# A change to a kernel

A Trainium2 kernel in raw Bass. Each change is traced through the code before it is run; then its result is given, and at the end why.

## The inputs

From the reference program:

~~~python
D_MODEL = 1024
BATCH = 1
SEQ = 1024
DEPTH = 1
DEC_BATCH = 8
DEC_SEQ = 8
PAST_LEN = 2048
PAGE_SIZE = 128
N_HEADS = 8
HEAD_DIM = 64
ATT_WIDTH = N_HEADS * HEAD_DIM
IDX_HEADS = 8
IDX_DIM = 64
TOPK_MAX = 256
Q_BLOCK = 128
HG_HEADS = 4
HG_DK = 128
HG_DV = 128
HG_QK_WIDTH = HG_HEADS * HG_DK
HG_WIDTH = HG_HEADS * HG_DV
HG_CHUNK = 64
PLE_DIM = 256
RMS_EPS = 1e-6
IN_SPLITS = (ATT_WIDTH, ATT_WIDTH, ATT_WIDTH, ATT_WIDTH, IDX_HEADS * IDX_DIM, IDX_DIM, IDX_HEADS, HG_QK_WIDTH, HG_QK_WIDTH, HG_WIDTH, HG_WIDTH, D_MODEL, D_MODEL)
N_IN = sum(IN_SPLITS)
kernel_name = "hybrid_dsa_hgrn2_gated_merge_step"
_drawn_inputs = setup_inputs
def setup_inputs(seed: int = 0) -> dict:
    key = jax.random.key(seed)
    ks = jax.random.split(key, 24)
    n_pages = PAST_LEN // PAGE_SIZE
    n_used = DEC_BATCH * n_pages
    n_phys = n_used + n_used // 4
    def nrm(k, shape, scale):
        return jax.random.normal(k, shape, jnp.float32) * scale
    perm = jax.random.permutation(ks[0], n_phys)
    page_table = perm[:n_used].reshape(DEC_BATCH, n_pages).astype(jnp.int32)
    lb_noise = nrm(ks[1], (DEPTH + 1, HG_QK_WIDTH), 0.3)
    hgrn_lb_logits = lb_noise.at[DEPTH].add(1.0)
    return {
        "x_prompt": nrm(ks[2], (BATCH, SEQ, D_MODEL), 1.0),
        "x_sample": nrm(ks[3], (DEC_BATCH, DEC_SEQ, D_MODEL), 1.0),
        "p_prompt": nrm(ks[4], (DEPTH, BATCH, SEQ, PLE_DIM), 1.0),
        "p_sample": nrm(ks[5], (DEPTH, DEC_BATCH, DEC_SEQ, PLE_DIM), 1.0),
        "cache_k": nrm(ks[6], (DEPTH, n_phys, PAGE_SIZE, N_HEADS, HEAD_DIM), 1.0),
        "cache_v": nrm(ks[7], (DEPTH, n_phys, PAGE_SIZE, N_HEADS, HEAD_DIM), 1.0),
        "cache_kidx": nrm(ks[8], (DEPTH, n_phys, PAGE_SIZE, IDX_DIM), 1.0),
        "state_hgrn": nrm(ks[9], (DEPTH, DEC_BATCH, HG_HEADS, HG_DK, HG_DV), 0.5),
        "page_table": page_table,
        "g_pre": 1.0 + nrm(ks[10], (DEPTH, D_MODEL), 0.05),
        "g_post": 1.0 + nrm(ks[11], (DEPTH, D_MODEL), 0.05),
        "w_in": nrm(ks[12], (DEPTH, D_MODEL, N_IN), D_MODEL ** -0.5),
        "hgrn_lb_logits": hgrn_lb_logits,
        "hgrn_norm_g": 1.0 + nrm(ks[13], (DEPTH, HG_DV), 0.05),
        "w_branch_a": nrm(ks[14], (DEPTH, ATT_WIDTH, D_MODEL), ATT_WIDTH ** -0.5),
        "w_branch_b": nrm(ks[15], (DEPTH, HG_WIDTH, D_MODEL), HG_WIDTH ** -0.5),
        "w_out": nrm(ks[16], (DEPTH, D_MODEL, D_MODEL), D_MODEL ** -0.5),
        "w_ple_gate": nrm(ks[17], (DEPTH, D_MODEL, D_MODEL), D_MODEL ** -0.5),
        "w_ple_proj": nrm(ks[18], (DEPTH, PLE_DIM, D_MODEL), PLE_DIM ** -0.5),
    }
def setup_inputs(seed=0):
    import zlib
    import numpy as np
    out = dict(_drawn_inputs(seed))
    spreads = {}
    factors = {}
    for name, (base, spread) in spreads.items():
        noise = np.random.default_rng([zlib.crc32(name.encode()), seed]).standard_normal(out[name].shape)
        drawn = base * np.exp(spread * noise) if base else spread * noise
        out[name] = jnp.asarray(drawn.astype(out[name].dtype))
    for name, factor in factors.items():
        out[name] = (out[name] * factor).astype(out[name].dtype)
    return out
~~~

## The kernel

This version passes the check below. Parts that the changes do not touch are left out, as marked.

~~~python
import concourse.bass as bass
from concourse import mybir
from contextlib import ExitStack
fp32 = mybir.dt.float32
bf16 = mybir.dt.bfloat16
f32r = mybir.dt.float32r
i32 = mybir.dt.int32
u8 = mybir.dt.uint8
ALU = mybir.AluOpType
ACT = mybir.ActivationFunctionType
AX = mybir.AxisListType
P = 128
D = 1024
# ... lines 14 to 19 stand in the diff
H, HD = 8, 64
AW = H * HD
HP = AW // P
TOPK = 256
FIRST_SEL = TOPK // P
HH = 4
PAST, PAGE = 2048, 128
NPG = PAST // PAGE
SK = PAST + NS
# ... lines 29 to 32 left out
WC = 256
# ... lines 34 to 41 left out
def hybrid_layer(nc, x_p, x_s, p_p, p_s, ck, cv, cki, st, pt, g_pre, g_post, w_in, lbl, hg_g, w_a, w_b, w_o,
                 w_pg, w_pp, y_p, y_s, k_p, v_p, ki_p, s_p, k_s, v_s, ki_s, s_s):
    with ExitStack() as ctx:
        WORDS = 53210
        base = -(-nc.sbuf_base // 64) * 64
        places = []
        def place_at(a, words):
            assert a + words <= WORDS, a + words
            pad = a % 8
            places.append(nc.alloc_sbuf_tensor_at(f"buf{len(places)}", [P, pad + words], fp32,
                                                  offset=base + 4 * (a - pad)))
            return places[-1][:, pad:pad + words]
        PS = ctx.enter_context(nc.psum_tensor("PS", [P, 8 * 512], fp32))
        top = [0]
        def take(words):
            a = top[0]
            top[0] += words
            return place_at(a, words)
        ident = take(128)
# ... lines 61 to 69 stand in the diff
        epst = take(1)
        hgg = take(1)
        lbl_t = take(8).rearrange("p (r h) -> p r h", r=2)
        lb = take(HH)
        omlb = take(HH)
        pt_sb = take(NPG * BS).bitcast(i32)
        ss = take(TILES)
        rs = take(TILES * 2)
        stat = take(5)
        neg_half = take(1)
        lm_f = take(P)
        def rounded(name, start, k, n):
            t = nc.alloc_sbuf_tensor_at(name, [P, k * n], f32r, offset=base + 4 * start)
            return t[:, :].rearrange("p (k n) -> p k n", k=k)
        take(-top[0] % 16)
# ... lines 85 to 87 left out
        Y = top[0]
# ... lines 89 to 96 left out
        Z = top[0]
# ... lines 98 to 118 left out
        NREL, NKC, NPI = 3, 4, 4
# ... lines 120 to 149 left out
        SI = max(qz_at + 4 * wide, ZS + n_isc + H * NQ)
        ki_new = rounded("ki_new", SI, 1, NS)[:, 0, :]
        xq = at(SI + NS)
        qiS = xq(HP * NS).rearrange("p (k t) -> p k t", k=HP)
        pgi = [xq(4 * 64).rearrange("p (g d) -> p g d", g=4) for _ in range(NPI)]
        xq = at(ZS + n_isc + SK + 7 * NJ)
        both = xq(2 * SK)
        junk, cums = both[:, 0:SK], both[:, SK:2 * SK]
        more = xq(SK // 2).bitcast(bf16)
        qT = at(Z)(HP * NT).rearrange("p (k t) -> p k t", k=HP)
        attT = qT
        assert HP * NT <= 5 * NT
        xq = at(ZS)
# ... lines 163 to 179 stand in the diff
        NKP = 8
        kpage = [xk(AW) for _ in range(2)] + near[:NKP - 2]
        vpage = near[NKP - 2:] + [xv(AW) for _ in range(4)]
        NVP = len(vpage)
        assert 4 * NKP <= 4 * NPG and NVP >= 8 and NVP % 2 == 0
        Qz = at(WORDS - HP * BS * 32)(HP * BS * 32).rearrange("p (k b h q) -> p k b h q", k=HP, b=BS, h=4)
        C = HH * P
        def four(a):
            return a.rearrange("p (h t) -> p h t", h=HH)
        dec, hv = KT, VN
# ... lines 190 to 192 left out
        xd = at(Y)
# ... lines 194 to 197 left out
        S = [four(xd(C)) for _ in range(2)]
# ... lines 199 to 223 left out
        UN = [xo(D) for _ in range(4)] + [xo2(D) for _ in range(4)] + [xp(D)]
# ... lines 225 to 275 left out
        for kind, mat in (("ya", w_a), ("yb", w_b)):
# ... lines 277 to 285 left out
        for kind, n in (("ga", HP), ("hg", HP), ("ma", KD), ("mb", KD), ("hq", HH), ("hk", HH), ("f", HH), ("hv", HH)):
# ... lines 287 to 306 left out
        for kind, x in tail_steps:
# ... lines 308 to 350 left out
        def bank(b, n=1):
            return PS[:, 512 * b:512 * (b + n)]
# ... lines 353 to 416 left out
        for x in range(NX):
# ... lines 418 to 420 left out
            mixed.append(("S", x, None))
# ... lines 422 to 427 left out
        mixed.append(("C", 4, None))
        dense(len(left) * n_mm)
        spread_at = mixed.index(("B", 0, None))
        idx_ring = {e[0:2]: r for r, e in enumerate([e for e in mixed if e[0] in "RITS"])}
# ... lines 432 to 452 stand in the diff
        n_smp = sum(e[0] not in "MX" for e in smp_plan)
        given = [0, 0]
        def some(share):
            given[0] += share
            while given[1] < len(smp_plan) and (sum(e[0] not in "MX" for e in smp_plan[:given[1] + 1])
                                                <= given[0] * n_smp / (8 * NM) or smp_plan[given[1]][0] in "MX"):
                plan.append(smp_plan[given[1]])
# ... lines 460 to 478 left out
        ring_no = {e: r for r, e in enumerate([e for e in plan if e[0] in "KSPOTA"])}
# ... lines 480 to 508 left out
        def sem(name):
            if name not in made:
                made[name] = ctx.enter_context(nc.semaphore(name))
            return made[name]
# ... lines 513 to 522 left out
        def ring_kept(e):
            return sem(f"ring2_kept_{keeper(e)}"), kept_no[e]
        def serial(eng):
            count = {}
            def run(ins, s_, wait=True):
                count[s_.name] = count.get(s_.name, 0) + 1
                ins.then_inc(s_, 1)
                if wait:
                    eng.wait_ge(s_, count[s_.name])
# ... lines 532 to 535 left out
            return bank({0: 7, 1: 6}.get(n, 1))
        def ring_bank(e):
            return bank(ring_bank_no[e])
        def ring_copy(eng, run, copy, e):
            kind, a, x = e
# ... lines 541 to 548 stand in the diff
                                            accum_out=smx[:, x:x + 1]), done)
            elif kind == "P":
                o = o.rearrange("p (j t) -> p j t", t=P)
                if x < n_pch - 1:
                    run(copy(PTs[x % PTC], o), done)
                else:
                    run(copy(PTs[x % PTC][0:NS, 0, :], o[0:NS, 0, :]), done)
            elif kind == "T":
                nj = min(4, att_steps[a][0] + 1 - 4 * x)
                run(copy(PTp[a % 2][:, 4 * x:4 * x + nj, :], o.rearrange("p (j t) -> p j t", t=P)[:, 0:nj, :]), done)
            elif kind == "A":
# ... lines 560 to 567 stand in the diff
        def idx_load(eng, x, own, name):
            if x >= NXT:
                return
            c, b = smp_x[x]
            if x >= NPI:
                eng.wait_ge(sem("ring_full"), idx_ring["T", x - NPI] + 1)
            for g in own[x % 2]:
                col = b * NPG + 4 * c + g
# ... lines 576 to 587 left out
        def _(sp):
# ... lines 589 to 658 left out
            for x in range(2):
                page_load(sp, kpage[x], ck, 0, x, sem(f"kpage_load{x}"))
            for n in (seg["qk"][1] - 1, seg["qk"][1] - 2):
                sp.wait_ge(*freed(n))
            store(k_p[0, 0].rearrange("(i p) h d -> p i (h d)", p=P), KN[:, 0:QT, :])
            store(k_s[0].rearrange("b t h d -> (b t) (h d)"), KN[0:NS, QT, :])
# ... lines 665 to 686 stand in the diff
            sp.wait_ge(sem("ring2_full"), len(ring_no))
            for h in range(HH):
                sp.dma_start(hvT[:, h, :], gates_d[slab["hv"] + h]).then_inc(sem("hg_value_rows"), 16)
            for b in range(2):
                sp.dma_start(S0[b], st[0, b].rearrange("h k v -> k h v")).then_inc(sem(f"state_load{b}"), 16)
            ngl = 0
            def gates_to(m):
                nonlocal ngl
                for g in range(ngl, min(m, len(back))):
                    if g >= NGL:
                        u = g - NGL + 1
                        sp.wait_ge(*((sem("att_gated"), u) if u <= HP else (sem("gate_used"), u - HP)))
# ... lines 699 to 722 left out
            def p_load(i):
                src = p_p[0, 0, P * i:P * i + P, :] if i < QT else p_s[0].rearrange("b t d -> (b t) d")
                sp.dma_start(ptile[i % NPT][0:rows_of(i), :], src).then_inc(sem(f"row_load{i % NPT}"), 16)
# ... lines 726 to 742 left out
            for c in range(D // WC):
                for i in range(TILES):
                    sp.wait_ge(sem("out_y"), TILES * c + i + 1)
                    r, w = rows_of(i), slice(WC * c, WC * c + WC)
                    dst = y_p[0, P * i:P * i + P, :] if i < QT else y_s.rearrange("b t d -> (b t) d")
# ... lines 748 to 752 left out
        def _(pool):
            run = serial(pool)
            s_ = sem("consts")
            run(nc.gpsimd.memset(ident, 0.0), s_)
            run(nc.gpsimd.affine_select(out=ident, in_=ident, compare_op=ALU.not_equal, fill=1.0, base=0,
                                        pattern=[[-1, P]], channel_multiplier=1), s_)
            run(nc.gpsimd.memset(epst, EPS), sem("first_consts"))
            ns = 0
            def split_to(m):
                nonlocal ns
                for u in range(ns, min(m, len(units))):
# ... lines 764 to 770 left out
                    for k in range(0, kc, step):
                        ks = slice(k, k + step)
                        run(nc.gpsimd.tensor_tensor(lo[:, ks], raw[:, ks], hi[:, ks].bitcast(fp32), ALU.subtract),
                            s_ if k + step < kc else sem("w_split"))
                ns = max(ns, m)
            split_to(2)
            run(nc.gpsimd.memset(ones, 1.0), s_)
            run(nc.gpsimd.memset(neg_half, -0.5), s_)
            def mask(view, tests):
                run(nc.gpsimd.memset(view, 1.0), s_)
                for base, cm, pattern in tests:
                    run(nc.gpsimd.affine_select(out=view, in_=view, compare_op=ALU.is_ge, fill=0.0, base=base,
                                                pattern=pattern, channel_multiplier=cm), s_)
            run(nc.gpsimd.memset(q_eq, 0.0), s_)
            for d in range(-7, 8):
# ... lines 786 to 804 stand in the diff
            for x in range(NPI):
                idx_load(pool, x, POOL_PAGES, "idx_pages_pool")
            for at_, (kind, x, part) in enumerate(mixed):
                if kind == "T":
# ... lines 809 to 816 left out
                elif kind == "I":
                    i = idx_steps[x][0]
                    if x + 1 == NI or idx_steps[x + 1][0] != i:
                        pool.wait_ge(sem("idx_summed"), x + 1)
                        v = isc_p[:, ioff[i] + P * i:ioff[i] + P * (i + 1)]
                        run(nc.gpsimd.affine_select(out=v, in_=v, compare_op=ALU.is_ge, fill=FLOOR, base=0,
                                                    pattern=[[-1, P]], channel_multiplier=1), sem("idx_masked"))
            pool.wait_ge(sem("idx_sample_kept"), 5)
            v = isc_s[0:NS, PAST:SK]
            run(nc.gpsimd.affine_select(out=v, in_=v, compare_op=ALU.is_ge, fill=FLOOR, base=0,
                                        pattern=[[-1, NS]], channel_multiplier=1), sem("idx_masked"))
            run(nc.gpsimd.affine_select(out=v.rearrange("p (b q) -> p b q", b=BS),
                                        in_=v.rearrange("p (b q) -> p b q", b=BS), compare_op=ALU.is_ge, fill=FLOOR,
                                        base=TS - 1, pattern=[[TS, BS], [0, TS]], channel_multiplier=-1),
                sem("idx_masked"))
            pool.wait_ge(sem("stored"), 16 * 2)
            for i in range(FIRST_SEL):
                v = mb_p[:, moff[i]:moff[i + 1]]
                run(nc.gpsimd.memset(v, 0.0), s_)
                run(nc.gpsimd.affine_select(out=v, in_=v, compare_op=ALU.is_ge, fill=-BIG, base=P * i,
                                            pattern=[[-1, P * (i + 1)]], channel_multiplier=1),
                    s_ if i < FIRST_SEL - 1 else sem("causal_bias"))
            n_silu = 0
            for g, (n, kind) in enumerate(kept_rows):
# ... lines 841 to 843 left out
                if kind in SILU:
                    pool.wait_ge(*freed(n))
                    run(nc.gpsimd.tensor_tensor(gb[g % NGB], gb[g % NGB], zt[n_silu % 2], ALU.mult), sem("gate_silu"))
                    n_silu += 1
            split_to(SPLIT)
            for l in range(LEVELS):
                half, blk = 1 << l, 2 << l
                m = lm_f.rearrange("p (n b) -> p n b", b=blk)
                run(nc.gpsimd.memset(lm_f, 0.0), s_)
                right = m[:, :, half:blk]
                run(nc.gpsimd.memset(right, 1.0), s_)
                nb = P // blk
                run(nc.gpsimd.affine_select(out=right, in_=right, compare_op=ALU.is_ge, fill=0.0, base=0,
                                            pattern=[[-blk, nb], [0, half]], channel_multiplier=1), s_)
                run(nc.gpsimd.affine_select(out=right, in_=right, compare_op=ALU.is_ge, fill=0.0, base=half - 1,
                                            pattern=[[blk, nb], [0, half]], channel_multiplier=-1), s_)
                for h in range(HH):
                    run(nc.gpsimd.tensor_copy(levelm[:, l, h, :], lm_f), s_)
# ... lines 862 to 872 stand in the diff
                    pool.wait_ge(sem("hg_decay"), l)
                for g in groups_at(l):
                    pool.wait_ge(sem("hg_pairs"), pair_no[l, groups[g][1] - 1] + 1)
                    kl = side(hk, g, l, False)
                    run(nc.gpsimd.tensor_tensor(kl, kl, decay(g, l, True), ALU.mult), sem("hg_keys"))
            for k in range(HP):
                pool.wait_ge(sem(f"gate_load{k % NGL}"), 16 * (k // NGL + 1))
                run(nc.gpsimd.tensor_tensor(attT[:, k, :], attT[:, k, :], gl[k % NGL], ALU.mult), sem("att_gated"))
            for k in range(HP):
                pool.wait_ge(sem("att_high"), k + 1)
                run(nc.gpsimd.tensor_tensor(att_lo[:, k, :], attT[:, k, :], att_hi[:, k, :].bitcast(fp32),
# ... lines 884 to 907 left out
        def _(pe):
            mm = nc.tensor.matmul
# ... lines 910 to 1004 left out
            def first_turns(r):
# ... lines 1006 to 1011 left out
                elif r == 2:
                    pe.wait_ge(sem("wis_ready"), 2)
                    o = ring()
                    tr(o[0:H, 0:NS], wis[0:NS, QT, :], ident[0:NS, 0:NS]).then_inc(sem("ring_full"), 1)
                else:
                    pe.wait_ge(sem("ring_free"), 3)
                    o = ring()
                    mm(o[0:NS, 0:NS], rep_h[0:H, :], wT[0:H, :], start=True, stop=True).then_inc(sem("ring_full"), 1)
            for kind, x, part in mixed:
# ... lines 1021 to 1053 left out
                elif kind == "W":
# ... lines 1055 to 1058 left out
                    pe.wait_ge(sem("smp_ring_free"), smp_no["S", x] + 1)
# ... lines 1060 to 1081 left out
            def scores_of_two(m):
# ... lines 1083 to 1086 left out
                for c in range(0, nk, 512):
                    w = min(512, nk - c)
                    if c:
                        for e in borrowed[m]:
                            pe.wait_ge(*ring_kept(e))
                    for e in range(2):
                        p0 = 64 * e
# ... lines 1094 to 1097 left out
            def ring2(e):
                if e in after_bias:
                    pe.wait_ge(sem("att_max"), after_bias[e])
                if before_in_bank[e]:
                    pe.wait_ge(*ring_kept(before_in_bank[e]))
                return ring_bank(e)
            pe.wait_ge(sem("topk_bias"), NJ)
            for e in plan:
# ... lines 1106 to 1108 left out
                elif kind == "T":
                    if x == 0:
                        pe.wait_ge(sem("att_normed"), b + 1)
                    o, i = ring2(e), att_steps[b][0]
                    for j in range(4 * x, min(4 * x + 4, i + 1)):
                        last = tr(o[:, P * (j - 4 * x):P * (j - 4 * x) + P], Pp[b % NPP][:, P * j:P * j + P], ident)
                    last.then_inc(sem("ring2_full"), 1)
                elif kind == "A":
                    for t_ in (turns(2 * b), turns(2 * b + 1)):
                        for t__ in t_:
                            pe.wait_ge(*ring_kept(t__))
                    o, (i, k) = ring2(e), att_pairs[b]
                    for j in range(i + 1):
                        for h in range(2):
                            last = mm(o[64 * h:64 * h + 64, 0:P], VN[:, j, HD * (2 * k + h):HD * (2 * k + h) + HD],
# ... lines 1124 to 1130 stand in the diff
                        last = tr(o[:, k, :], kpage[n % NKP][:, P * k:P * k + P], ident)
                    last.then_inc(sem("ring2_full"), 1)
# ... lines 1133 to 1147 stand in the diff
                elif kind == "P":
                    if x in (0, 2):
                        pe.wait_ge(sem("smp_exp"), 2 * b + 1 + x // 2)
                    o = ring2(e).rearrange("p (j t) -> p j t", t=P)
                    for j in range(4 * x, min(4 * x + 4, NPB)):
                        w = P if j < NPG else NS
# ... lines 1154 to 1175 stand in the diff
            def pairs(l, i):
                r, t = rows_of(i), slice(P * i, P * i + rows_of(i))
                n = pair_no[l, i]
                if n >= 3:
# ... lines 1180 to 1182 left out
                for h in range(HH):
                    if half >= 32:
                        for s0 in range(0, P, 2 * half):
                            s1, s2 = s0 + half, s0 + 2 * half
                            last = mm(o[s0:s1, h, s1:s2], hk[:, h, P * i + s0:P * i + s1], hq[:, h, P * i + s1:P * i + s2],
                                      start=True, stop=True, skip_group_check=True)
                    else:
                        last = mm(o[0:r, h, 0:r], hk[:, h, t], hq[:, h, t], start=True, stop=True)
# ... lines 1191 to 1221 left out
            def update(i):
# ... lines 1223 to 1225 left out
                u_ = four(bank(5 + i % 2))
# ... lines 1227 to 1239 left out
            def sample_state(b):
                pe.wait_ge(sem(f"state_load{b % 2}"), 16 * (b // 2 + 1))
                o = four(bank(0))
                for h in range(HH):
                    last = mm(o[:, h, TS * b:TS * b + TS], S0[b % 2][:, h, :],
                              hq[:, h, SEQ + TS * b:SEQ + TS * b + TS], start=False, stop=b == BS - 1,
                              skip_group_check=True)
# ... lines 1247 to 1251 left out
                u_ = four(bank(2 if b % 2 else 7))
# ... lines 1253 to 1285 left out
            pe.wait_ge(sem("att_split"), HP)
# ... lines 1287 to 1299 left out
            def done(last, n, u, s_):
                if n % TILES == TILES - 1:
                    last.then_inc(sem("unit_used"), 1)
                else:
                    last.then_inc(s_, 1)
# ... lines 1305 to 1315 left out
            def out_u(c, i, ks):
# ... lines 1317 to 1324 left out
                if final:
                    done(last, n, u, sem("u_full"))
# ... lines 1327 to 1383 left out
        def _(act):
# ... lines 1385 to 1427 left out
            def keep(n):
# ... lines 1429 to 1432 left out
                if layout == "T":
                    dst = {"q": qT}[kind]
# ... lines 1435 to 1438 left out
                dst = {"k": KN, "v": VN, "hv": hv}[kind]
# ... lines 1440 to 1452 left out
            run(A(ki_new, kiT[:, SEQ:NT], ACT.Copy), sem("ki_kept"))
            for kind, x, part in mixed:
# ... lines 1455 to 1462 left out
                elif kind == "R":
# ... lines 1464 to 1470 left out
                    elif x == 2:
                        run(A(wT[0:H, :], o[0:H, 0:NS], ACT.Copy), sem("ring_free"))
                    else:
                        run(A(Wm[0:NS, :], o[0:NS, 0:NS], ACT.Copy), sem("ring_free"))
                elif kind == "I":
# ... lines 1476 to 1480 left out
                    run(A(rel[x % NREL][:, 0:w], o[:, 0:w], ACT.Relu, scale=HD ** -0.5), sem("ring_free"))
# ... lines 1482 to 1536 left out
            for i in range(TILES):
# ... lines 1538 to 1540 left out
                run(A(KT[:, :, P * i:P * i + r], o[:, :, 0:r], ACT.Copy), sem("k_kept"))
# ... lines 1542 to 1563 left out
            def keep_keys(n, i):
# ... lines 1565 to 1568 left out
                dst = KdN[i % 2] if i < QT else KdS
                run(A(dst[0:r, :, :], four(kd_bank(n))[0:r, :, :], ACT.Copy), sem("hg_kd_kept"))
            keep_keys(0, QT)
            keep_keys(1, 0)
            for i in range(QT):
# ... lines 1574 to 1577 left out
                if 2 <= i < 2 + HP:
                    act.wait_ge(sem("att_gated"), i - 1)
                    run(A(att_hi[:, i - 2, :], attT[:, i - 2, :], ACT.Copy), sem("att_high"))
            act.wait_ge(sem("hg_sout"), 1)
            run(A(oT[:, :, SEQ:NT], four(bank(0))[:, :, 0:NS], ACT.Copy), sem("hg_last_kept"))
# ... lines 1583 to 1618 left out
            for c in range(4):
                for i in range(TILES):
                    n, r = TILES * c + i, rows_of(i)
                    act.wait_ge(*filled_out(n, UO, sem("u_full")))
                    u_ = UN[i][0:r, WC * c:WC * c + WC]
                    run(A(u_, bank(4 + n % 4)[0:r, 0:WC], ACT.Copy), sem("u_kept"))
# ... lines 1625 to 1642 left out
        def _(dve):
# ... lines 1644 to 1652 left out
            def norm_rows(i):
# ... lines 1654 to 1656 left out
                run(V.scalar_tensor_tensor(out=x_, in0=x_, scalar=rs[0:r, TILES + i:TILES + i + 1], in1=gpre[0:r, :],
                                           op0=ALU.mult, op1=ALU.mult), sem("x_normed"))
# ... lines 1659 to 1668 left out
            for kind, x in early:
# ... lines 1670 to 1678 left out
                if (kind, x) == ("J", 8):
                    dve.wait_ge(*job_kept(6))
                    run(V.tensor_copy(ki_hi[:, 0, :], kiT[:, 0:SEQ]), sem("ki_split"))
# ... lines 1682 to 1686 left out
            run(V.tensor_scalar(omlb, lb, -1.0, 1.0, ALU.mult, ALU.add), sem("omlb_ready"))
            dve.wait_ge(sem("consts_done"), 1)
            dve.wait_ge(sem("ring_free"), 2)
            run(V.tensor_scalar(wis[:, 0:QT, :], kiN[:, 0:QT, 64:KIW], H ** -0.5, None, ALU.mult), sem("wis_ready"))
            run(V.tensor_scalar(wis[0:NS, QT, :], kiN[0:NS, QT, 64:KIW], H ** -0.5, None, ALU.mult), sem("wis_ready"))
# ... lines 1692 to 1694 left out
            def spread():
# ... lines 1696 to 1698 left out
                for e in range(2):
                    own, other = slice(64 * e, 64 * e + 64), slice(64 - 64 * e, 128 - 64 * e)
                    src = qiS[own].rearrange("p k (b q) -> p k b q", b=BS)
# ... lines 1702 to 1712 left out
                src = Wm[0:NS, :].rearrange("p (b q) -> p b q", b=BS)
# ... lines 1714 to 1718 left out
            for kind, x, part in mixed:
                if kind == "B":
                    spread()
                elif kind == "I":
# ... lines 1723 to 1725 left out
                    dst = isc_p[:, ioff[i] + c:ioff[i] + c + w]
                    src = rel[x % NREL][:, 0:w]
                    if h == 0:
                        run(V.tensor_scalar(dst, src, wis[:, i, 0:1], None, ALU.mult), sem("idx_summed"))
# ... lines 1730 to 1767 left out
            def bias(j):
# ... lines 1769 to 1773 left out
                run(V.tensor_tensor_scan(cs, ones[0:r, 0:1].broadcast_to([r, w]), eq, 0.0, ALU.mult, ALU.add), ch)
                run(V.scalar_tensor_tensor(out=eq, in0=cs, scalar=RR[0:r, j:j + 1], in1=eq, op0=ALU.is_le,
                                           op1=ALU.mult), ch)
                run(V.scalar_tensor_tensor(out=eq, in0=v, scalar=t, in1=eq, op0=ALU.is_gt, op1=ALU.add), ch)
                i = FIRST_SEL + j
                dst = mb_p[:, moff[i]:moff[i + 1]] if i < QT else mb_s[0:NS, :]
                run(V.tensor_scalar(dst, eq, -1.0, BIG, ALU.add, ALU.mult), sem("topk_bias"))
# ... lines 1781 to 1783 left out
            for j in range(NJ):
                bias(j)
            for n in (seg["qk"][0] + 2, seg["qk"][0] + 3):
                dve.wait_ge(*freed(n))
# ... lines 1788 to 1795 stand in the diff
                kind, b, x = e
                if kind == "R":
                    i, p_ = att_steps[b][0], Pp[b % NPP]
                    nk = P * (i + 1)
                    dve.wait_ge(sem("att_scores"), b + 1)
                    if b >= NPP:
                        dve.wait_ge(sem("ring2_full"), ring_no[turns(b - NPP)[-1]] + 1)
# ... lines 1803 to 1805 left out
                elif kind == "N":
# ... lines 1807 to 1809 left out
                    p_ = Pp[b % NPP][:, 0:nk]
                    run(V.tensor_scalar(p_, p_, rinv[:, q:q + 1], None, ALU.mult), sem("att_normed"))
                elif (kind, x) == ("X", 0):
                    run(V.tensor_reduce(snm, smx[:, 0:5], AX.X, ALU.min), sem("smp_max"))
                elif kind == "M":
# ... lines 1815 to 1823 stand in the diff
                n = G[l + 1].shape[2]
                two = G[l][:, :, 0:2 * n].rearrange("p h (n two) -> p h n two", two=2)
                run(V.tensor_tensor(G[l + 1], two[:, :, :, 0], two[:, :, :, 1], ALU.mult), sem("hg_decay"))
            dve.wait_ge(sem("hg_decay_rows"), 16 * HH)
            decays(0)
            decays(1)
            dve.wait_ge(sem("ring2_full"), len(ring_no))
            run(V.memset(S[0], 0.0), sem("hg_state_zero"))
            def scale(l, g):
                if l == 0:
                    t = slice(*tokens(g))
                    run(V.tensor_tensor(hq[:, :, t], hq[:, :, t], dec[:, :, t], ALU.mult), sem("hg_q"))
                else:
                    q = side(hq, g, l - 1, True)
                    run(V.tensor_tensor(q, q, decay(g, l - 1, False), ALU.mult), sem("hg_q"))
# ... lines 1839 to 1870 left out
            for i in range(QT):
# ... lines 1872 to 1874 left out
                u_ = four(bank(5 + i % 2))
# ... lines 1876 to 1883 left out
                u_ = four(bank(2 if b % 2 else 7))
                for h in range(HH):
                    run(V.scalar_tensor_tensor(out=S1[b % 2][:, h, :], in0=S0[b % 2][:, h, :],
                                               scalar=G[3][:, h, SEQ // TS + b:SEQ // TS + b + 1], in1=u_[:, h, :],
                                               op0=ALU.mult, op1=ALU.add), ch if h < HH - 1 else sem("hg_sstate"))
                if b + 2 < BS:
                    values(b + 2)
            def norm(h):
# ... lines 1892 to 1896 left out
                run(V.tensor_tensor(oT[:, h, :], oT[:, h, :], gl[g % NGL], ALU.mult), sem("gated"))
                run(V.memset(stat[0:1, 1:2], 0.0), sem("gate_used"))
            def mix(m):
# ... lines 1900 to 1904 left out
                for j, (p_, d_) in enumerate(t_parts(n, mixT[:, blk, :] if kind == "ya" else mt)):
                    run(V.tensor_tensor(d_, p_, g_parts[j][1], ALU.mult), free_sem["dve", n % 2] if j else ch)
# ... lines 1907 to 1937 left out
            for i in range(TILES):
                r = rows_of(i)
                dve.wait_ge(sem("u_squares"), i + 1)
                run(V.tensor_reduce(gsum[0:r, i:i + 1], gss[0:r, 4 * i:4 * i + 4], AX.X, ALU.add), sem("out_mean"))
# ... lines 1942 to 1950 left out
            for c in range(4):
                for i in range(TILES):
                    n, r = TILES * c + i, rows_of(i)
                    dve.wait_ge(sem("out_sig"), n + 1)
                    s_, y = sgo[n % 2][0:r, :], UN[i][0:r, WC * c:WC * c + WC]
                    run(V.tensor_tensor(s_, bank(4 + n % 4)[0:r, WC:2 * WC], s_, ALU.mult), ch)
                    run(V.tensor_tensor(y, y, s_, ALU.add), sem("out_y"))
# ... lines 1958 to 1980 left out
~~~

## The check

Each version is built for the chip and then run in the instruction-level simulator with its race detector on. The run must end, and the outputs must be finite and agree with the reference within bounds. A version can fail by a data race, a semaphore race, a deadlock, NaN or inf, wrong values, a read of memory that it has not written, or a refusal by the build. The simulator fills memory that was never written with NaN and refuses most reads of bytes that still belong to an earlier tile.

## Change 1, to the kernel above

~~~diff
--- before.py
+++ after.py
@@ -14,6 +14,7 @@
 KD = D // P
 SEQ, BS, TS = 1024, 8, 8
 NS = BS * TS
+NPR = BS // 2
 NT = SEQ + NS
 QT = SEQ // P
 TILES = QT + 1
@@ -61,9 +62,9 @@
         ones = take(128)
         LEVELM = top[0]
         levelm = take(1024).bitcast(u8).rearrange("p (l h t) -> p l h t", l=8, h=HH)
-        head_of = take(P)
+        head_of = [take(P) for _ in range(2)]
         row_of = take(HP * TS)
-        sel_b = take(BS * P // 2).bitcast(bf16).rearrange("p (b k h q) -> p b k h q", b=BS, k=HP, h=4)
+        sel_b = take(NPR * P // 2).bitcast(bf16).rearrange("p (b k h q) -> p b k h q", b=NPR, k=HP, h=4)
         q_eq = take(64)
         rep_h = take(64)
         b_of = take(8)
@@ -163,17 +164,17 @@
         KT = xq(HP * NT).rearrange("p (k t) -> p k t", k=HP)
         VN = xq(TILES * AW).rearrange("p (i n) -> p i n", i=TILES)
         KN = VN
-        NPP, PTC = 3, 2
+        NPP, PTC, NKT = 3, 2, 3
         xf = at(Y)
         Pp = [xf(SEQ) for _ in range(NPP)]
         PTp = [xf(SEQ).rearrange("p (j t) -> p j t", t=P) for _ in range(2)]
-        KTb = [xf(HP * 512).rearrange("p (k t) -> p k t", k=HP) for _ in range(2)]
+        KTb = [xf(HP * 512).rearrange("p (k t) -> p k t", k=HP) for _ in range(NKT)]
         PTs = [xf(512).rearrange("p (j t) -> p j t", j=4) for _ in range(PTC)]
         Psm = xf(SK)
-        outm = xf(P)
+        outm = [xf(P) for _ in range(2)]
         mx, nm, rsum, rinv = [xf(4) for _ in range(4)]
         smx, srs, (snm, sri) = xf(8), xf(2), [xf(1) for _ in range(2)]
-        n_near = (Z - Y - 3 * SEQ - 2 * SEQ - 2 * HP * 512 - PTC * 512 - SK - P - 28) // AW
+        n_near = (Z - Y - 3 * SEQ - 2 * SEQ - NKT * HP * 512 - PTC * 512 - SK - 2 * P - 28) // AW
         near = [xf(AW) for _ in range(n_near)]
         NPB = NPG + 1
         xk, xv = at(Z + HP * NT), at(ZS + HP * NT + TILES * AW)
@@ -432,21 +433,31 @@
         RB = 4 + NI
         smp_no = {e: r - RB for e, r in idx_ring.items() if e[0] in "TS"}
         n_pch = (NPB + 3) // 4
+        halves = [(c, u) for c in range(NPG // 4) for u in range(2)]
+        page_at = [(2 * p + u, 4 * c + g) for p in range(NPR) for c, u in halves for g in range(4)]
+        page_no = {bg: n for n, bg in enumerate(page_at)}
         smp_plan = []
-        for b in range(BS + 1):
-            for c in range(n_pch):
-                if b < BS:
-                    for g in range(4 * c, min(4 * c + 4, NPG)):
-                        smp_plan += [("K", b, g)] + ([("X", b - 1, 1)] if b >= 1 and g == 1 else [])
-                if (b, c) == (BS, 0):
-                    smp_plan += [("X", b - 1, 1)]
-                if c == 0 and b >= 2:
-                    smp_plan += [("O", b - 2, 0)]
-                smp_plan += [("P", b - 1, c)] if b >= 1 else []
-                for x in ([c - 1] if c else []) + ([c] if c == n_pch - 1 else []):
-                    smp_plan += ([("S", b, x)] if b < BS else []) + ([("V", b - 1, x)] if b >= 1 else [])
-            smp_plan += ([("M", b - 1, 0)] if b >= 1 else []) + ([("X", b, 0)] if b < BS else [])
-        smp_plan += [("O", BS - 1, 0)]
+        for p in range(NPR + 1):
+            for j in range(len(halves) + 1):
+                if j < len(halves) and p < NPR:
+                    c, u = halves[j]
+                    for g in range(4 * c, 4 * c + 4):
+                        smp_plan += [("K", 2 * p + u, g)] + ([("X", p - 1, 1)] if p >= 1 and (j, g) == (0, 1) else [])
+                if (p, j) == (NPR, 0):
+                    smp_plan += [("X", p - 1, 1)]
+                if j == 0 and p >= 2:
+                    smp_plan += [("O", p - 2, 0)]
+                if j % 2 == 0 and p >= 1:
+                    smp_plan += [("P", p - 1, j // 2)]
+                if j % 2 == 0 and j and p < NPR:
+                    smp_plan += [("S", p, j // 2 - 1)] + ([("S", p, j // 2)] if j == len(halves) else [])
+                if j and p >= 1:
+                    c, u = halves[j - 1]
+                    smp_plan += [("V", 2 * (p - 1) + u, c)]
+                    if j == len(halves):
+                        smp_plan += [("V", 2 * (p - 1) + u_, n_pch - 1) for u_ in range(2)]
+            smp_plan += ([("M", p - 1, 0)] if p >= 1 else []) + ([("X", p, 0)] if p < NPR else [])
+        smp_plan += [("O", NPR - 1, 0)]
         def turns(n):
             return [("T", n, q) for q in range(att_steps[n][0] // 4 + 1)]
         plan = []
@@ -541,8 +552,8 @@
             o, done = ring_bank(e), ring_kept(e)[0]
             eng.wait_ge(sem("ring2_full"), ring_no[e] + 1)
             if kind == "K":
-                c = x // 4
-                run(copy(KTb[c % 2][:, :, P * (x % 4):P * (x % 4) + P], o.rearrange("p (k t) -> p k t", k=HP)), done)
+                c = page_no[a, x] // 4
+                run(copy(KTb[c % NKT][:, :, P * (x % 4):P * (x % 4) + P], o.rearrange("p (k t) -> p k t", k=HP)), done)
             elif kind == "S":
                 c, w = chunks_s[x]
                 run(nc.vector.tensor_scalar(Psm[:, c:c + w], o[:, 0:w], -1.0, HUGE, ALU.mult, ALU.min,
@@ -560,8 +571,8 @@
                 i, k = att_pairs[a]
                 run(copy(attT[:, k, P * i:P * i + P], o[:, 0:P]), done)
             else:
-                run(copy(attT[:, :, SEQ + TS * a:SEQ + TS * a + TS],
-                         o[:, 0:HP * TS].rearrange("p (k q) -> p k q", k=HP)), done)
+                run(copy(attT[:, :, SEQ + 2 * TS * a:SEQ + 2 * TS * (a + 1)].rearrange("p k (u q) -> p k u q", u=2),
+                         o[:, 0:2 * HP * TS].rearrange("p (u k q) -> p k u q", u=2, k=HP)), done)
         def page_load(eng, dst, cache, b, g, s_):
             r = eng.value_load(pt_sb[0:1, b * NPG + g:b * NPG + g + 1], min_val=0, max_val=cache.shape[1] - 1)
             eng.dma_start(dst, cache[0][bass.ds(r, 1), :, :, :].rearrange("a p h d -> p (a h d)")).then_inc(s_, 16)
@@ -665,22 +676,22 @@
             sp.wait_ge(sem("unit_used"), SPLIT)
             for kind, b, x in smp_plan:
                 if kind == "K":
-                    n = b * NPG + x
+                    n = page_no[b, x]
                     if n < 2:
                         continue
                     if n >= NKP:
-                        sp.wait_ge(sem("ring2_full"), ring_no["K", (n - NKP) // NPG, (n - NKP) % NPG] + 1)
+                        sp.wait_ge(sem("ring2_full"), ring_no[("K", *page_at[n - NKP])] + 1)
                     page_load(sp, kpage[n % NKP], ck, b, x, sem(f"kpage_load{n % NKP}"))
                     if n == NKP - 1:
                         for n_ in (seg["v"][1] - 1, seg["v"][1] - 2):
                             sp.wait_ge(*freed(n_))
                         store(v_p[0, 0].rearrange("(i p) h d -> p i (h d)", p=P), VN[:, 0:QT, :])
                         store(v_s[0].rearrange("b t h d -> (b t) (h d)"), VN[0:NS, QT, :])
-                if (kind, x) == ("S", 0) and b >= BS - HH:
-                    h = b - (BS - HH)
+                if kind == "S" and b >= 2 and x in (0, 2):
+                    h = 2 * (b - 2) + x // 2
                     sp.dma_start(hk[:, h, :], gates_d[slab["hk"] + h]).then_inc(sem("hg_rows"), 16)
                     sp.dma_start(hq[:, h, :], gates_d[slab["hq"] + h]).then_inc(sem("hg_rows"), 16)
-            sp.wait_ge(sem("ring2_full"), ring_no["S", BS - 1, n_pch - 1] + 1)
+            sp.wait_ge(sem("ring2_full"), ring_no["S", NPR - 1, n_pch - 1] + 1)
             for h in range(HH):
                 sp.wait_ge(sem("att_scores"), 2 * max(m + 1 for m in range(NM) if att_pairs[m][1] == h))
                 sp.dma_start(dec[:, h, :], gates_d[slab["f"] + h]).then_inc(sem("hg_decay_rows"), 16)
@@ -786,19 +797,20 @@
                 run(nc.gpsimd.affine_select(out=q_eq, in_=q_eq, compare_op=ALU.not_equal, fill=1.0, base=8 * d,
                                             pattern=[[-1, NS]], channel_multiplier=1), s_)
             for k in range(HP):
-                mask(head_of[32 * k:32 * k + 32].rearrange("p (h d) -> p h d", h=2),
-                     [(0, 1, [[-TS, 2], [0, HD]]), (TS - 1, -1, [[TS, 2], [0, HD]])])
+                for u in range(2):
+                    mask(head_of[u][32 * k:32 * k + 32].rearrange("p (h d) -> p h d", h=2),
+                         [(-2 * TS * u, 1, [[-TS, 2], [0, HD]]), (2 * TS * u + TS - 1, -1, [[TS, 2], [0, HD]])])
             run(nc.gpsimd.memset(row_of, 0.0), s_)
-            for h in range(2):
+            for h in range(4):
                 run(nc.gpsimd.affine_select(out=row_of, in_=row_of, compare_op=ALU.not_equal, fill=1.0,
                                             base=-TS * h, pattern=[[-32, HP], [-1, TS]], channel_multiplier=1), s_)
             mask(b_of[0:NS], [(0, 1, [[-8, BS]]), (7, -1, [[8, BS]])])
             mask(rep_h[0:H], [(0, -8, [[1, NS]]), (7, 8, [[-1, NS]])])
             run(nc.gpsimd.memset(sel_b[0:NS], 0.0), s_)
-            for h in range(2):
+            for h in range(4):
                 run(nc.gpsimd.affine_select(out=sel_b[0:NS, :, :, h, :], in_=sel_b[0:NS, :, :, h, :],
-                                            compare_op=ALU.not_equal, fill=1.0, base=0,
-                                            pattern=[[-TS, BS], [0, HP], [-1, TS]], channel_multiplier=1), s_)
+                                            compare_op=ALU.not_equal, fill=1.0, base=-TS * (h // 2),
+                                            pattern=[[-2 * TS, NPR], [0, HP], [-1, TS]], channel_multiplier=1), s_)
             run(nc.gpsimd.memset(stat[0:1, 4:5], 0.0), sem("consts_done"))
             split_to(seg_unit["gates"] + 1)
             pool.wait_ge(sem("small_load"), 16 * 4)
@@ -862,11 +874,11 @@
             run(nc.gpsimd.memset(stat[0:1, 4:5], 0.0), sem("halvings_done"))
             pool.wait_ge(sem("unit_used"), SPLIT)
             pool.wait_ge(sem("topk_bias"), NJ)
-            pool.wait_ge(sem("ring2_full"), ring_no["K", 0, 7] + 1)
+            pool.wait_ge(sem("ring2_full"), ring_no[("K", *page_at[7])] + 1)
             for n in range(BS * NPG):
                 if n >= NVP:
                     pool.wait_ge(sem("vpage_used"), n - NVP + 1)
-                page_load(pool, vpage[n % NVP], cv, n // NPG, n % NPG, sem(f"vpage_load{n % NVP // 2}"))
+                page_load(pool, vpage[n % NVP], cv, *page_at[n], sem(f"vpage_load{n % NVP // 2}"))
             pool.wait_ge(sem("hg_decay_rows"), 16 * HH)
             for l in range(LEVELS):
                 if l >= 1:
@@ -1124,7 +1136,7 @@
                                       PTp[h][:, j, :], start=j == 0, stop=j == i, skip_group_check=True)
                     last.then_inc(sem("ring2_full"), 1)
                 elif kind == "K":
-                    n = b * NPG + x
+                    n = page_no[b, x]
                     pe.wait_ge(sem(f"kpage_load{n % NKP}"), 16 * (n // NKP + 1))
                     o = ring2(e).rearrange("p (k t) -> p k t", k=HP)
                     for k in range(HP):
@@ -1133,15 +1145,17 @@
                 elif kind == "S":
                     c, w = chunks_s[x]
                     if x < 4:
-                        for g in range(4 * x + 2, 4 * x + 4):
-                            pe.wait_ge(*ring_kept(("K", b, g)))
+                        for u in range(2):
+                            for g in range(4 * x + 2, 4 * x + 4):
+                                pe.wait_ge(*ring_kept(("K", 2 * b + u, g)))
                     if b == 0 and x == 0:
                         pe.wait_ge(sem("queries_spread"), 1)
                     o = ring2(e)
-                    for k in range(HP):
-                        keys = KTb[x % 2][:, k, :] if x < 4 else KT[:, k, SEQ:NT]
-                        mm(o[32 * k:32 * k + 32, 0:w], Qz[:, k, b, :, :].rearrange("p h q -> p (h q)"), keys,
-                           start=True, stop=False, skip_group_check=True)
+                    for u in range(2):
+                        for k in range(HP):
+                            keys = KTb[page_no[2 * b + u, 4 * x] // 4 % NKT][:, k, :] if x < 4 else KT[:, k, SEQ:NT]
+                            mm(o[32 * k:32 * k + 32, 0:w], Qz[:, k, 2 * b + u, :, :].rearrange("p h q -> p (h q)"), keys,
+                               start=u == 0, stop=False, skip_group_check=True)
                     mm(o[:, 0:w], sel_b[0:NS, b, :, :, :].rearrange("p k h q -> p (k h q)"),
                        mb_s[0:NS, c:c + w], start=False, stop=True, skip_group_check=True)\
                         .then_inc(sem("ring2_full"), 1)
@@ -1154,22 +1168,26 @@
                         last = tr(o[0:w, j - 4 * x, :], Psm[:, P * j:P * j + w], ident)
                     last.then_inc(sem("ring2_full"), 1)
                 elif kind == "V":
-                    if b >= 1 and x == 0:
-                        pe.wait_ge(sem("smp_outm"), b)
-                    pe.wait_ge(*ring_kept(("P", b, x)))
+                    u = b % 2
+                    if b >= 2 and x == 0:
+                        pe.wait_ge(sem("smp_outm"), b - 1)
+                    pe.wait_ge(*ring_kept(("P", b // 2, x)))
                     for j in range(4 * x, min(4 * x + 4, NPB)):
-                        n = b * NPG + j
                         if j < NPG:
+                            n = page_no[b, j]
                             pe.wait_ge(sem(f"vpage_load{n % NVP // 2}"), 32 * (n // NVP + 1))
                         for k in range(HP):
                             r = P if j < NPG else NS
                             v_ = vpage[n % NVP] if j < NPG else VN[0:NS, QT, :]
-                            last = mm(bank(7)[32 * k:32 * k + 32, 0:P], PTs[x % PTC][0:r, j - 4 * x, 32 * k:32 * k + 32],
+                            last = mm(bank(7)[32 * k:32 * k + 32, P * u:P * u + P], PTs[x % PTC][0:r, j - 4 * x, 32 * k:32 * k + 32],
                                       v_[0:r, P * k:P * k + P], start=j == 0, stop=j == NPG, skip_group_check=True)
                         last.then_inc(sem("vpage_used") if j < NPG else sem("smp_pv"), 1)
                 elif kind == "O":
-                    pe.wait_ge(sem("smp_outm"), b + 1)
-                    mm(ring2(e)[:, 0:HP * TS], outm, row_of, start=True, stop=True).then_inc(sem("ring2_full"), 1)
+                    pe.wait_ge(sem("smp_outm"), 2 * b + 2)
+                    o = ring2(e)
+                    for u in range(2):
+                        last = mm(o[:, HP * TS * u:HP * TS * (u + 1)], outm[u], row_of, start=True, stop=True)
+                    last.then_inc(sem("ring2_full"), 1)
             for e in latest.values():
                 pe.wait_ge(*ring_kept(e))
             pe.wait_ge(sem("hg_rows"), 16 * 2 * HH)
@@ -1788,8 +1806,11 @@
             run(V.memset(Qz, 0.0), ch)
             for h in range(H):
                 p0 = 64 * (h % 2)
-                src = qT[p0:p0 + 64, h // 2, SEQ:NT].rearrange("p (b q) -> p b q", b=BS)
-                run(V.tensor_copy(Qz[p0:p0 + 64, h // 2, :, h % 2, :], src), ch if h < H - 1 else sem("queries_spread"))
+                src = qT[p0:p0 + 64, h // 2, SEQ:NT].rearrange("p (b u q) -> p b u q", u=2, q=TS)
+                dst = Qz[p0:p0 + 64, h // 2].rearrange("p (b u) h q -> p b u h q", u=2)
+                for u in range(2):
+                    run(V.tensor_copy(dst[:, :, u, 2 * u + h % 2, :], src[:, :, u, :]),
+                        ch if (h, u) < (H - 1, 1) else sem("queries_spread"))
             dve.wait_ge(sem("causal_bias"), 1)
             dve.wait_ge(sem("unit_used"), SPLIT)
             for e in plan:
@@ -1815,9 +1836,10 @@
                     dve.wait_ge(sem("smp_exp"), 2 * b + 2)
                     run(V.tensor_reduce(sri, srs, AX.X, ALU.add), ch)
                     run(V.reciprocal(sri, sri), ch)
-                    dve.wait_ge(sem("smp_pv"), b + 1)
-                    run(V.scalar_tensor_tensor(out=outm, in0=bank(7)[:, 0:P], scalar=sri, in1=head_of, op0=ALU.mult,
-                                               op1=ALU.mult), sem("smp_outm"))
+                    for u in range(2):
+                        dve.wait_ge(sem("smp_pv"), 2 * b + u + 1)
+                        run(V.scalar_tensor_tensor(out=outm[u], in0=bank(7)[:, P * u:P * u + P], scalar=sri,
+                                                   in1=head_of[u], op0=ALU.mult, op1=ALU.mult), sem("smp_outm"))
                 elif e in ring_no and keeper(e) == "dve":
                     ring_copy(dve, run, V.tensor_copy, e)
             def decays(l):
~~~

### Trace

1. Hunks in order.
- NPR = 4 is added.
- `head_of` becomes two buffers. `sel_b` is indexed by pair.
- KTb gets NKT = 3 slots and `outm` gets two. `n_near` shrinks.
- `smp_plan` is rebuilt over pairs p and eight `halves` (c, u). `page_at` and `page_no` are added.
- `ring_copy` indexes KTb by `page_no // 4 % 3`, and kind O writes 16 attT columns.
- The sp loads follow `page_no`, and `hg_rows` loads trigger on S with b >= 2 and x in (0, 2).
- The Pool masks change, and the V-page loads follow `page_at`.
- PE K, S, V and O change. V now writes bank 7 columns `P * u:P * u + P`.
- DVE spreads Qz by u. M makes two `outm` with two `smp_outm` increments.

2. Space. KTb adds 2048 words and `outm` 128 between Y and Z, and `n_near` subtracts exactly those. With 512-word pages that is 4 or 5 fewer near pages. The assert `NVP >= 8 and NVP % 2 == 0` must still hold. Z and Y come from omitted lines, so the total cannot be formed. In front of Y, `sel_b` falls from 512 to 256 words and `head_of` gains 128, so nothing grows there.

3. Do K pages keep one order? `page_at` starts (0,0..3), (1,0..3), (0,4..7), and the plan's K entries run over p, then (c, u), then g, the same. For n = 8, sp waits for the transpose of page_at[0] = (0,0), the earlier tenant of kpage[0]. The last page is 127 = (7,15) in slot 7, freed by page 119. The orders agree.

4. Can KTb be overwritten early? Group number is 8p + j. S(0,0) is issued at j = 2 and reads groups 0 and 1 (slots 0 and 1), while group 2 sits in slot 2. Group 3 takes slot 0, and its transposes follow S(0,0) on PE. At j = 8, S(p,3) reads groups 6 and 7. The next pair's group 8 uses slot 2, and group 9 uses slot 0 afterwards. S waits for the last two kept pages of each u. Since TensorE matmuls complete in program order, the copy behind `ring2_full` of the later K is safe.

5. Is S accumulated properly? Each k writes quadrant k: u = 0 has start=True and u = 1 has start=False. The bias matmul then adds to all four quadrants. The starts clear different quadrants, so no sum is lost. Qz places u in h-slots 2u and 2u+1 and zeroes the rest, so each row receives only its own sample's keys. `sel_b` base -8*(h//2) with pattern -16 per pair picks token 16p + 8u + q, which matches. For x = 4 both u add over the same new keys, again with disjoint rows.

6. Head masks. In block k, row 32k + 16u + 8h + q is selected. For u = 1, the tests are base -16 and base 23, giving rows 16..23 for h = 0 and 24..31 for h = 1. `row_of` puts ones at 32k + 8h + q for four h, so summing outm[u] yields the right q. O writes columns 0..31 and 32..63 by two complete single matmuls, so the second start clears bits but no data. The copy's (u, k, q) view lands on SEQ + 16a + 8u + q.

7. PTs and Psm. P(p,0) is issued at j = 0 of the next trip and P(p,1) at j = 2. P(p,2) reuses PTs[0] at j = 4, after V for c = 0 ran at j = 1 and 2. P(p,4) comes at j = 8, after V for c = 2 at j = 5 and 6. S(p+1,0) overwrites Psm chunk 0 at j = 2, after P(p,0). Slots hold.

8. V pages. V order is the (c, u) order, equal to `page_at`. `vpage_used` rises by one per page, 128 in all, and the load waits count both pages of a pair slot. V(2p+u, 4) raises `smp_pv` twice per pair. M waits for 2b+1 and 2b+2, and O waits for `smp_outm` 2b+2. No count is short.

9. V's accumulation in bank 7. The line is `last = mm(bank(7)[32 * k:32 * k + 32, P * u:P * u + P], ... start=j == 0, stop=j == NPG, skip_group_check=True)`. Can two groups be open there at once? By hand for pair 0, PE issues:
- V(0,0): j = 0..3, columns 0..127, with start at j = 0.
- V(1,0): j = 0..3, columns 128..255, with start at j = 0.
- V(0,1): j = 4..7, columns 0..127, start=False.

The Trainium skill's PSUM page says a first_mm matmul clears the written bits of the whole 2 KiB bank on the quadrants it writes, whatever columns it covers. The start of V(1,0) for k = 0 therefore clears quadrant 0's bits in columns 0..127, and k = 1..3 do likewise in theirs. V(0,1) at j = 4 then finds clear bits and overwrites the sum over pages 0 to 3. Later j accumulate from there.

10. Follow that to the output. Sample 0 ends as pages 4..15 plus the new tokens, still divided by the full exponent sum, since `srs` covers all keys. With 256 selected of about 2048 positions, pages 0 to 3 carry roughly a quarter of the weight. Sample 1 is intact because no start follows its own j = 0. Samples 2, 4 and 6 lose the same part. The result is finite and goes through attT into y_s. `skip_group_check=True` means the group check is not applied to these matmuls.

11. M against V in the same bank. M for u = 0 waits only `smp_pv` >= 2b + 1, raised by V(2b,4). It then reads `bank(7)[:, 0:P]` while V(2b+1,4) may still write columns 128..255 of bank 7. The bytes are disjoint, yet the skill's PSUM page calls any two engines on one bank and quadrant a collision. No printed wait orders them, so a bank-level detector could stop here before the comparison. That is a real second fault; on bytes alone it is not a race.

12. V(2,0) waits for `smp_outm` >= 1 only, while M's u = 1 read might remain. V(2,0) also needs P(1,0) kept. P(1,0) waits `smp_exp` 3, whose exponent would follow `smp_max` from X(1,0), queued on DVE behind both M operations. The exponent's own wait is in omitted lines.

13. `hg_rows`: S with b = 2, 3 and x = 0, 2 gives h = 0..3, each once, 8 loads, so 128 = `16 * 2 * HH`.

14. Weighing. The lost partial sums occur on every schedule, with the interleaving fixed by PE program order. The bank overlap of step 11 depends on timing and on whether disjoint columns are reported. The forecast is finite wrong values in y_s, with a bank conflict as the rival.

Verdict before the run: it gives wrong values (chance of passing: 4 in 100).

### Result

The version failed with a data race.

~~~text
PsumBankConflict: PSUM bank conflict (core 0): DVE READ(PS) and the earlier PE WRITE(PS) both use PSUM bank 7, partitions 0-31, and nothing orders them: the earlier instruction is PE instruction #5486 and engine DVE is only synchronized with PE instructions through #5485.
Prior Instruction I-13705 :  PE Matmult wait:S[ring2_kept_act]>=72 out=[dt.float32@PS_set+3712:[[4096, 32], [1, 128]]] in=[dt.float32@buf66_136_set+4096:[[4608, 64], [1, 128]], dt.float32@buf75_145_set:[[512, 64], [1, 32]]] start_tensor_calc=False stop_tensor_calc=True tile_size=(64, 32) tile_position=(0, 0) 
Current Instruction I-23228 : DVE TensorScalarPtr wait:S[smp_pv]>=1 out=[dt.float32@buf78_148_set:[[128, 128], [1, 128]]] in=[dt.float32@PS_set+3584:[[4096, 128], [1, 128]], dt.float32@buf87_157_set+3:[[4, 128], [1, 1]], dt.float32@buf3_52_set:[[128, 128], [1, 128]]] op0=AluOpType.mult reverse0=False op1=AluOpType.mult reverse1=False apply_transpose=False is_tensor_scalar_addr=False is_scalar_tensor_tensor=True is_tensor_tensor_scan=False negate_second_output=False  update:S[smp_outm]++1
~~~

## Trying a fix

Step 11: DVE's `smp_pv` >= 1 read at PS_set+3584 covers PE through #5485; #5486, at +3712, is V(1,4)'s first matmul. M must wait `2 * b + 2` before both reads. Step 9's start in that bank needs mending too: only u = 0 may clear.

~~~diff
--- before.py
+++ after.py
@@ -1181,5 +1181,5 @@
                             v_ = vpage[n % NVP] if j < NPG else VN[0:NS, QT, :]
                             last = mm(bank(7)[32 * k:32 * k + 32, P * u:P * u + P], PTs[x % PTC][0:r, j - 4 * x, 32 * k:32 * k + 32],
-                                      v_[0:r, P * k:P * k + P], start=j == 0, stop=j == NPG, skip_group_check=True)
+                                      v_[0:r, P * k:P * k + P], start=(j, u) == (0, 0), stop=j == NPG, skip_group_check=True)
                         last.then_inc(sem("vpage_used") if j < NPG else sem("smp_pv"), 1)
                 elif kind == "O":
@@ -1837,6 +1837,6 @@
                     run(V.tensor_reduce(sri, srs, AX.X, ALU.add), ch)
                     run(V.reciprocal(sri, sri), ch)
+                    dve.wait_ge(sem("smp_pv"), 2 * b + 2)
                     for u in range(2):
-                        dve.wait_ge(sem("smp_pv"), 2 * b + u + 1)
                         run(V.scalar_tensor_tensor(out=outm[u], in0=bank(7)[:, P * u:P * u + P], scalar=sri,
                                                    in1=head_of[u], op0=ALU.mult, op1=ALU.mult), sem("smp_outm"))
~~~

Both V groups end before M reads, and M follows both in the plan, so no cycle arises. V(2p,0) clears the quadrant bits; V(2p+1,0) then overwrites its clear columns and later pages add. The next pair's V follows an O that already waits for both `smp_outm` increments. No count or space changes. The risk is a fault in the left-out exponent or ring lines that the early stop hid. Chance of passing: 83 in 100.

The patched version passed the check.

The run confirms that the patched waits and starts together pass the check. It tests neither hunk alone, and the patched version was not run on a chip. The patch cures both faults. It gives up the overlap of M's u = 0 read with V(2b + 1, 4). One place could be firmer: V's own `b - 1` wait is too weak by itself and rests on the earlier O's `2 * b + 2`.

## Why change 1 failed

Two engines need an order per PSUM bank and quadrant, not per column: the Trainium skill's PSUM page says to guard that way, since the hardware does not arbitrate. Before the change one sample at a time used bank 7: V(b, 0) waited for `smp_outm` b and M for `smp_pv` b + 1, so M's read and the next V's write were both fenced.

The second fault has its own rule: a start clears the written bits of the whole bank on its quadrants, so of two groups open in one bank and quadrant only the first may start. One sample per bank kept that true before.

A chip would be harmed when the accesses overlap: `PSUM_COLLISION`, and M's read can return wrong data (not run).

The trace in hindsight. Step 14 went wrong, not the search. Step 11 had the exact pair, but closed with "on bytes alone it is not a race" and left open whether a detector reports disjoint columns. The PSUM page that it cited counts by bank × quadrant. The report rests on missing order, and the run stopped on it before the outputs were compared, so timing was no ground for ranking it second.

Step 12 looked for cover in an omitted wait. Printed lines settle it: V's own wait at b = 2 gives only 1, but O(0, 0) stands earlier in the plan and makes PE wait for `smp_outm` 2, after both reads of pair 0. The same holds for each later pair.

Step 8's "No count is short" is true of the columns alone: for bank 7, M's first wait of 2b + 1 is one short.

Steps 9 and 10 hold by the PSUM page. No run shows the lost pages by themselves, because the first version stopped earlier and the patched version mends the start together with the wait.

To carry over. When a change puts two accumulations in different columns of one PSUM bank, order every read by another engine before or after each write to the same bank and quadrant, whichever columns the two touch. Check too that the second group's start does not clear the first's bits while the first still has matmuls to add.
